# A change to a kernel

A Trainium2 kernel in raw Bass. Each change is traced through the code before it is run; then its result is given, and at the end why.

## The inputs

From the reference program:

~~~python
D_MODEL = 2048
BATCH = 1
SEQ = 256
DEPTH = 2
DEC_BATCH = 8
DEC_SEQ = 16
PAST_LEN = 128
CHUNK = 64
N_EVEN = (DEPTH + 1) // 2
N_ODD = DEPTH // 2
EPS = 1e-6
A_HEADS = 4
A_WIDTH = D_MODEL
A_HEAD_DIM = A_WIDTH // A_HEADS
GMLP_CHUNK = 128
B_HEADS = 8
B_DK = D_MODEL // B_HEADS
B_DV = D_MODEL // B_HEADS
B_WIDTH = B_HEADS * B_DV
ROPE_BASE = 10000.0
C_HEADS = 8
C_DK = D_MODEL // C_HEADS
C_DV = 2 * C_DK
C_WIDTH = C_HEADS * C_DV
GLA_RANK = 16
GLA_GATE_NORM = 16.0
GLA_BLOCK = 16
E_SPLITS = [A_WIDTH, A_WIDTH, A_WIDTH, B_HEADS * B_DK, B_HEADS * B_DK, B_WIDTH, B_WIDTH]
E_IN = sum(E_SPLITS)
E_MIX = A_WIDTH + B_WIDTH
O_SPLITS = [C_HEADS * C_DK, C_HEADS * C_DK, C_WIDTH, C_WIDTH, GLA_RANK]
O_IN = sum(O_SPLITS)
O_MIX = C_WIDTH
kernel_name = 'streaming_gmlp_retnet_gla_adaln'
_drawn_inputs = setup_inputs
def setup_inputs(seed: int = 0) -> dict:
    key = jax.random.key(seed)
    ks = jax.random.split(key, 24)
    f32 = jnp.float32
    nrm = lambda k, shape, s: jax.random.normal(k, shape, f32) * s
    return {
        'x_prompt': nrm(ks[0], (BATCH, SEQ, D_MODEL), 1.0),
        'x_sample': nrm(ks[1], (DEC_BATCH, DEC_SEQ, D_MODEL), 1.0),
        'state_ret': nrm(ks[2], (N_EVEN, DEC_BATCH, B_HEADS, B_DK, B_DV), B_DK ** -0.5),
        'state_gla': nrm(ks[3], (N_ODD, DEC_BATCH, C_HEADS, C_DK, C_DV), C_DK ** -0.5),
        'c_prompt': nrm(ks[4], (BATCH, D_MODEL), 1.0),
        'c_sample': nrm(ks[5], (DEC_BATCH, D_MODEL), 1.0),
        'norm_g': 1.0 + nrm(ks[6], (DEPTH, D_MODEL), 0.02),
        'w_mod': nrm(ks[7], (DEPTH, D_MODEL, 3 * D_MODEL), D_MODEL ** -0.5),
        'b_mod': nrm(ks[8], (DEPTH, 3 * D_MODEL), 0.02),
        'w_in_e': nrm(ks[9], (N_EVEN, D_MODEL, E_IN), D_MODEL ** -0.5),
        'gmlp_ln_g': 1.0 + nrm(ks[10], (N_EVEN, A_WIDTH), 0.02),
        'gmlp_ws': nrm(ks[11], (N_EVEN, A_HEADS, GMLP_CHUNK, GMLP_CHUNK), GMLP_CHUNK ** -0.5),
        'gmlp_bs': 1.0 + nrm(ks[12], (N_EVEN, A_HEADS, GMLP_CHUNK), 0.02),
        'ret_norm_g': 1.0 + nrm(ks[13], (N_EVEN, B_DV), 0.02),
        'w_out_e': nrm(ks[14], (N_EVEN, E_MIX, D_MODEL), E_MIX ** -0.5),
        'w_in_o': nrm(ks[15], (N_ODD, D_MODEL, O_IN), D_MODEL ** -0.5),
        'w_gk2': nrm(ks[16], (N_ODD, GLA_RANK, C_HEADS * C_DK), GLA_RANK ** -0.5),
        'b_gk': nrm(ks[17], (N_ODD, C_HEADS * C_DK), 0.02),
        'gla_norm_g': 1.0 + nrm(ks[18], (N_ODD, C_DV), 0.02),
        'w_out_o': nrm(ks[19], (N_ODD, O_MIX, D_MODEL), O_MIX ** -0.5),
        'final_g': 1.0 + nrm(ks[20], (D_MODEL,), 0.02),
    }
def setup_inputs(seed=0):
    import zlib
    import numpy as np
    out = dict(_drawn_inputs(seed))
    spreads = {}
    factors = {'gmlp_ln_g': 23.303,
     'gmlp_bs': 19.395,
     'ret_norm_g': 27.508,
     'b_gk': 4.852,
     'gla_norm_g': 100.645,
     'final_g': 23.025}
    for name, (base, spread) in spreads.items():
        noise = np.random.default_rng([zlib.crc32(name.encode()), seed]).standard_normal(out[name].shape)
        drawn = base * np.exp(spread * noise) if base else spread * noise
        out[name] = __import__('jax').numpy.asarray(drawn.astype(out[name].dtype))
    for name, factor in factors.items():
        out[name] = (out[name] * factor).astype(out[name].dtype)
    return out
~~~

## The kernel

This version passes the check below. Parts that the changes do not touch are left out, as marked.

~~~python
from contextlib import ExitStack
import numpy as np
import concourse.bass as bass
from concourse import mybir
from concourse.alu_op_type import AluOpType as ALU
F32 = mybir.dt.float32
F32R = mybir.dt.float32r
U8 = mybir.dt.uint8
ACT = mybir.ActivationFunctionType
P = 128
D = 2048
KT = D // P
NB = 8
LS = 16
NT = 3
NTOK = NT * P
SMP = 2 * P
W = 512
PAST = 128
A_HEADS, B_HEADS, C_HEADS = 4, 8, 8
# ... lines 21 to 31 left out
NSLOT = 4
GK = 2
LEAD = 16
# ... lines 35 to 46 left out
def build(nc, a, consts, outs):
    y_p, y_s, ret_p, ret_s, gla_p, gla_s, gmlp_v = outs
    gate_dram = nc.dram_tensor("gate_rows", [2, NC9, D], F32, kind="Internal").ap()
# ... lines 50 to 56 left out
    with ExitStack() as ctx:
# ... lines 58 to 63 left out
        acc = bank("acc", [P, NT, W])
# ... lines 65 to 67 left out
        raw = [sb(f"raw{j}", [P, GK, W]) for j in range(NSLOT)]
        whi = [sb(f"whi{j}", [P, GK, W], F32R) for j in range(NSLOT)]
        wlo = [sb(f"wlo{j}", [P, GK, W], F32R) for j in range(NSLOT)]
        hT = [sb("hT_hi", [P, KT, NTOK], F32R), sb("hT_lo", [P, KT, NTOK], F32R)]
# ... lines 72 to 75 left out
        modT = sb("modT", [P, 2 * KT, 10])
        cT = sb("cT", [P, KT, CROW], F32R)
# ... lines 78 to 98 left out
        cTf, cth = carve(10100, KT, NC9), carve(10244, KT, NC9)
        ws_nat, ws_diag = carve(512, A_HEADS, P), carve(1024, A_HEADS, P)
        wsT_all = carve(8704, A_HEADS, 2, P)
# ... lines 102 to 124 left out
        wlr_raw, koc = carve(C0 + 1410, KT, RANK), carve(C0 + 1410, DK)
# ... lines 126 to 138 left out
        flat = [t[:, :, :].rearrange("p a b -> p (a b)")[:, 0:KT * RANK].rearrange("p (k c) -> p k c", k=KT) for t in yT]
        wlr = flat
        out_tmp = {"gm": carve(5120, NT, W), "rt": carve(3216, NT, W), "gl": carve(2580, NT, W)}
        out_g = {"gm": carve(6656, 2, W), "rt": carve(5776, 2, W), "gl": carve(4116, 2, W)}
        names = """passed hi_ready lo_ready w_used acc_full const_in ws_in bs_in x_in c_in ident_done const_done
            cT_full th_done cT_done zero_done ws_zero ws_masked wsT_full wsT_done
            modsb_done sel_full sel_done ms_done rstd_done diag_done modT_done
            xT_full h_prompt h_done hT_hi_done hT_done
            ln_in wcur_done va_done va_out mix_full mix_done z_tanh y_done yb_full yb_hi yb_lo g_in x_added
# ... lines 148 to 152 left out
        raw_in = [sem(f"raw_in{j}") for j in range(NSLOT)]
# ... lines 154 to 158 left out
        def at_least(eng, sm, n):
            if not isinstance(n, int) or n > 0:
# ... lines 161 to 168 left out
        def walk(eng, e):
# ... lines 170 to 177 left out
            def out_panel(kind, ph, pn, before, last=False):
                kb, r, ai, yi, oi = {
                    "gm": (ph * 8, ph * 24 + (R_GM + 20), ph * 10 + (A_GM + 6), ph * 8 + (Y_GM + YB), ph * 4 + O_GM),
                    "rt": (ph * 8 + 16, ph * 20 + (R_RT + 16), ph * 12 + (A_RT + 8), ph * 8 + (Y_RT + YB), ph * 4 + O_RT),
                    "gl": (ph * 8, ph * 16 + (R_GL + 12), ph * 10 + (A_GL + 6), ph * 8 + (Y_GL + YB), ph * 4 + O_GL),
                }[kind]
                e["out"](kind, pn, kb, pn + r, pn + ai, yi, pn + oi, last, before)
            def out_panels(kind, ph, before):
                out_panel(kind, ph, 0, before)
                with eng.Fori(1, 4) as pn:
                    out_panel(kind, ph, pn, None)
            with eng.Fori(0, 2) as ph:
                gmlp_head(ph, 0, None)
                gmlp_head(ph, 1, ("gm", ph * 2, ph * 8 + Y_GM, 0))
                out_panels("gm", ph, ("gm", ph * 2 + 1, ph * 8 + (Y_GM + 4), 4))
# ... lines 193 to 208 left out
            with eng.Fori(1, 3) as pn:
                out_panel("gl", 3, pn, None)
# ... lines 211 to 225 left out
        def apart(eng):
            eng.sem_inc(s["passed"], 1)
# ... lines 228 to 233 left out
        def _(sp):
            def load(r, j, src):
                at_least(sp, s["lo_ready"], 4 * r + (j - 3))
                if not isinstance(r, int):
                    apart(sp)
# ... lines 239 to 243 left out
            def panel(r, src):
                for q in range(2):
                    for j in range(NSLOT):
# ... lines 247 to 250 left out
            def modulation(layer):
                def pair(mh):
                    for q in range(2):
                        for half in range(2):
                            for j in range(NSLOT):
# ... lines 256 to 263 left out
            def first_pair(pair):
                for q in range(2):
                    for half in range(2):
                        for j in range(NSLOT):
# ... lines 268 to 270 left out
            def gmlp(h, hh, r, ai, before):
                for q, part in enumerate((1, 0)):
                    for g in range(2 * NSLOT):
# ... lines 274 to 282 left out
            def ret(h, r, ai, oi, before):
                panel(r, two_projections(w_e, 3 * D, D, h))
                panel(r + 2, two_projections(w_e, 5 * D, D, h))
            def gla(h, r, ai, oi, before):
# ... lines 287 to 289 left out
            def out(kind, pn, kb, r, ai, yi, oi, last, before):
                layer = int(kind == "gl")
                for j in range(NSLOT):
                    load(r, j, wo[layer][:, bass.ds(kb + GK * j, GK), bass.ds(pn * W, W)])
# ... lines 294 to 306 left out
        def _(pool):
            def start():
                lead(pool, [s["x_added"], s["y_done"]])
# ... lines 310 to 312 left out
                pool.drain()
# ... lines 314 to 317 left out
                pool.memset(ws_diag, 0.0).then_inc(s["ws_zero"], 1)
                pool.dma_start(x[:, 0:2, :], a["x_prompt"][0].rearrange("(t p) d -> p t d", p=P)).then_inc(s["x_in"], 16)
                pool.dma_start(x[:, 2, :], a["x_sample"].rearrange("b l d -> (b l) d")).then_inc(s["x_in"], 16)
                pool.dma_start(ws_nat, a["gmlp_ws"][0].rearrange("h t s -> t h s")).then_inc(s["ws_in"], 16)
                pool.wait_ge(s["ws_zero"], 1)
                for b in range(NB):
                    pool.dma_start(ws_diag[LS * b:LS * b + LS, :, LS * b:LS * b + LS],
# ... lines 325 to 331 left out
            def modulation(layer):
                if layer == 0:
                    with pool.Fori(0, 2) as kind:
                        with pool.Fori(0, 2) as i:
                            mod_rows(0, kind * 2 + i, i)
                rsqrt(1 if layer == 0 else N_NORM_1)
                done = 0
                for i in range(2):
                    mh = 4 + i
                    mod_rows(layer, mh, i)
                    for q in range(2):
                        for k in range(done, (4, 8, 12, 16)[2 * i + q]):
                            pool.wait_ge(s["hT_hi_done"], layer * KT + k + 1)
                            pool.tensor_tensor(hT[1][:, k, :], hf[k % 2], hT[0][:, k, :].bitcast(F32),
                                               ALU.subtract).then_inc(s["hT_done"], 1)
# ... lines 347 to 350 left out
            def mod_rows(layer, mh, i):
                for q in range(2):
                    at_least(pool, s["sel_full"], mh * 2 + (12 * layer + q - 1) + LEAD)
                    apart(pool)
# ... lines 355 to 363 left out
            def gmlp(h, hh, r, ai, before):
                mod_rows(1, h, hh)
                at_least(pool, s["va_done"], h * NT + LEAD)
                apart(pool)
# ... lines 368 to 370 left out
                apart(pool)
# ... lines 372 to 374 left out
            def out(kind, pn, kb, r, ai, yi, oi, last, before):
                layer = int(kind == "gl")
# ... lines 377 to 379 left out
                if kind == "gl":
                    pool.wait_ge(s["pst_out"], kb * 4 + (16 * (B_HEADS + 2)))
                pool.wait_ge(acc_out[2], ai + LEAD)
                apart(pool)
                g = out_g[kind]
                pool.dma_start(g[:, 0, :], gate_dram[layer, 0, bass.ds(pn * W, W)].partition_broadcast(P))\
                    .then_inc(s["g_in"], 16)
                pool.dma_start(g[:, 1, :], gate_dram[layer, 1:NC9, bass.ds(pn * W, W)]
                               .rearrange("b (o n) -> b o n", o=1).to_broadcast([NB, LS, W])).then_inc(s["g_in"], 16)
                for t in range(NT):
                    pool.wait_ge(acc_out[t], ai + 1 + LEAD)
                    xs = x[:, t, bass.ds(pn * W, W)]
                    pool.tensor_tensor(xs, xs, out_tmp[kind][:, t, :], ALU.add).then_inc(s["x_added"], 1)
            def ret_setup():
                pool.wait_ge(s["x_added"], NT * O_RT + LEAD)
# ... lines 395 to 407 left out
            def st_free(uses):
                for c in range(NST):
                    pool.wait_ge(st_out[c], uses * 16)
                apart(pool)
# ... lines 412 to 414 left out
            def st_store(piece, dst, h, c, sc, n):
                pool.wait_ge(s["up_done"], sc * 2 + 2)
                apart(pool)
# ... lines 418 to 426 left out
            def ret(h, r, ai, oi, before):
# ... lines 428 to 430 left out
                apart(pool)
                spread_q(qkT[:, 0:KH, SMP:NTOK], h)
                pool.wait_ge(s["pst_done"], h + 1)
                apart(pool)
# ... lines 435 to 442 left out
            def gla_setup():
                pool.wait_ge(s["hT_done"], 2 * KT)
# ... lines 445 to 449 left out
            def gla(h, r, ai, oi, before):
# ... lines 451 to 453 left out
                apart(pool)
                spread_q(qd[:, :, SMP:NTOK], h)
                if not (isinstance(h, int) and h == C_HEADS - 1):
                    pool.wait_ge(s["gk_full"], h * KH + KH + LEAD)
                    apart(pool)
                    gate_weights(h + 1)
                pool.wait_ge(s["pst_done"], h * KH + (B_HEADS + KH))
                apart(pool)
                pool.dma_start(gla_p[0, 0, bass.ds(h, 1)].rearrange("o (k p) v -> p (o k) v", p=P), pstc)\
                    .then_inc(s["pst_out"], 16)
                for c in range(CH_GL):
                    st_store(gla_piece, gla_s[0], h, c, h * CH_GL + (N_RT + c), 2)
                    if 1 <= c <= NST:
                        pool.wait_ge(st_out[c - 1], h * 32 + 16 * (B_HEADS + 1))
                        apart(pool)
# ... lines 469 to 473 left out
            def finish():
                pool.wait_ge(s["x_added"], NT * 32 + LEAD)
                apart(pool)
# ... lines 477 to 482 left out
        def _(act):
            def split(r, j):
                jj, rr = (j + AHEAD) % NSLOT, r + (j + AHEAD) // NSLOT
                act.wait_ge(raw_in[jj], 32 * rr + 32)
                at_least(act, s["w_used"], 4 * r + j + LEAD)
                act.activation(whi[jj][:, :, :], raw[jj][:, :, :], ACT.Copy).then_inc(s["hi_ready"], 1)
            def splits(r):
                for j in range(NSLOT):
                    split(r, j)
            def start():
                lead(act, [s["modsb_done"]])
                act.wait_ge(s["cT_full"], 1)
                act.activation(cth, SC[:, 0:KT * NC9].rearrange("p (k c) -> p k c", k=KT), ACT.Tanh,
                               scale=0.5).then_inc(s["th_done"], 1)
                for j in range(AHEAD):
                    act.wait_ge(raw_in[j], 32)
                    act.activation(whi[j][:, :, :], raw[j][:, :, :], ACT.Copy).then_inc(s["hi_ready"], 1)
            def modulation(layer):
                if layer:
                    act.wait_ge(s["x_added"], NT * O_GL + LEAD)
                def panel_out(mh, q):
                    act.wait_ge(s["w_used"], mh * 16 + (4 * R_MOD[layer] + 8 * q + 8 + LEAD))
                    act.activation(modsb[q][0:CROW, :], T[q][0:CROW, :], ACT.Copy).then_inc(s["modsb_done"], 1)
                def gate_rows(mh, q):
                    act.wait_ge(s["sel_full"], mh * 2 + (12 * layer + q + 1) + LEAD)
                    at_least(act, gate_out[q], (mh - 4) * 16 + 32 * layer)
                    act.activation(gsb[q][0:NC9, :], OB[q][0:NC9, :], ACT.Copy).then_inc(s["sel_done"], 1)
                def pair(mh, gate, before):
                    for q in range(2):
                        last = (before, 1) if q == 0 else (mh, 0)
                        for g in range(2 * NSLOT):
                            split(mh * 4 + (R_MOD[layer] + 2 * q + g // NSLOT), g % NSLOT)
                            if g == 0 and last[0] is not None:
                                panel_out(*last)
                            if g == 3 and (gate if q else gate and mh == 5):
                                gate_rows(*last)
# ... lines 519 to 529 stand in the diff
                                prompt_block(x_block(n))
                def prompt_block(k):
                    if k < KT:
                        act.wait_ge(s["xT_full"], layer * KT + k + 1)
                        at_least(act, s["hT_done"], layer * KT + k - 1)
                        act.activation(hf[k % 2][:, 0:SMP], acc[:, k % 2, 0:SMP], ACT.Identity,
                                       scale=modT[:, KT + k, 0:1], bias=modT[:, k, 0:1]).then_inc(s["h_prompt"], 1)
                    if k:
# ... lines 538 to 544 stand in the diff
                    act.wait_ge(gate_out[q], 32 * (layer + 1))
            def turned(before, q0, wide=False):
                kind, h, yi, yb = before
                for q in (q0, q0 + 1):
                    src = turn_bank(q, wide)[:, 0:NTOK].rearrange("p (o n) -> p o n", o=1)
                    act.wait_ge(s["yb_full"], yi + (q + 1))
                    act.activation(yT[0][:, bass.ds(yb + q, 1), :],
                                   src, ACT.Copy, scale=0.5).then_inc(s["yb_hi"], 1)
            def ret_state(before):
                act.wait_ge(s["pst_full"], before[1] + 1)
                act.activation(pst, T[1][:, :].rearrange("p (k v) -> p k v", k=KH), ACT.Copy)\
                   .then_inc(s["pst_done"], 1)
            def gmlp(h, hh, r, ai, before):
                for q, (dst, a) in enumerate(((va, ai), (ug, ai + 1))):
                    rr = r + 4 * q
                    splits(rr)
                    splits(rr + 1)
                    if before and q == 0:
                        turned(before, 0)
                        turned(before, 2)
                        act.wait_ge(s["va_out"], before[1] * 16 + 16)
                    splits(rr + 2)
                    for j in range(3):
                        split(rr + 3, j)
                    for t in range(NT):
                        acc_ready(act, t, a, rr + 3, 2)
                        act.activation(dst[:, t, :], acc[:, t, :], ACT.Gelu_apprx_tanh).then_inc(acc_out[t], 1)
                    split(rr + 3, 3)
                    act.wait_ge(s["w_used"], 4 * rr + (16 + LEAD))
                    act.activation(modsb[q][0:CROW, :], OB[q][0:CROW, :], ACT.Copy).then_inc(s["modsb_done"], 1)
                splits(r + 8)
                splits(r + 9)
                for t in range(NT):
                    acc_ready(act, t, ai + 2, r + 9)
                    act.activation(wz[:, t, :], acc[:, t, :], ACT.Tanh, scale=0.5).then_inc(s["z_tanh"], 1)
            def out(kind, pn, kb, r, ai, yi, oi, last, before):
# ... lines 581 to 583 left out
                if kind == "rt" and before:
                    ret_state(before)
                split(r, 1)
                if kind != "rt" and before:
                    turned(before, 0, True)
                    turned(before, 2, True)
                    if kind == "gm":
                        act.wait_ge(s["va_out"], before[1] * 16 + 16)
                split(r, 2)
                if kind == "rt" and before:
# ... lines 594 to 596 left out
            def ret(h, r, ai, oi, before):
# ... lines 598 to 610 left out
                for t in range(NT):
                    acc_ready(act, t, ai, r + 1)
                    act.activation(qkr[:, t, :], acc[:, t, :], ACT.Copy).then_inc(acc_out[t], 1)
                split(r + 2, 0)
                split(r + 2, 1)
                for t in range(NT):
                    act.wait_ge(s["qkT_full"], h * NT + (t + 1))
                    if t == 0:
                        at_least(act, s["x_added"], oi * NT + LEAD)
# ... lines 620 to 624 left out
                for t in range(NT):
# ... lines 626 to 628 left out
                    act.activation(vb[:, t, :], acc[:, t, 0:DVB], ACT.Copy).then_inc(s["v_done"], 1)
                    act.activation(wb[:, t, :], acc[:, t, DVB:W], ACT.Tanh, scale=0.5).then_inc(s["z_tanh"], 1)
# ... lines 631 to 637 left out
            def gla(h, r, ai, oi, before):
# ... lines 639 to 643 left out
                act.drain()
                act.activation(ee, ee, ACT.Exp, scale=-1.0)
                act.drain()
# ... lines 647 to 654 left out
                for t in range(NT):
                    acc_ready(act, t, ai, r + 1)
                    act.activation(vc[:, t, :], acc[:, t, :], ACT.Copy).then_inc(acc_out[t], 1)
                act.wait_ge(s["dif_done"], h * 2 + 1)
                act.wait_ge(s["x_added"], oi * NT + LEAD)
# ... lines 660 to 666 left out
                act.drain()
# ... lines 668 to 693 left out
                for t in range(NT):
                    acc_ready(act, t, ai + 1, r + 3)
                    act.activation(vc[:, t, :], acc[:, t, :], ACT.Copy).then_inc(acc_out[t], 1)
# ... lines 697 to 700 left out
                for j in range(1, NSLOT):
                    split(r + 4, j)
                splits(r + 5)
                for t in range(NT):
# ... lines 705 to 707 left out
                    act.activation(wc[t], acc[:, t, :], ACT.Tanh, scale=0.5).then_inc(s["z_tanh"], 1)
# ... lines 709 to 718 left out
        def _(dve):
            def split(r, j):
                jj, rr = (j + AHEAD) % NSLOT, r + (j + AHEAD) // NSLOT
# ... lines 722 to 724 left out
            def splits(r):
                for j in range(NSLOT):
                    split(r, j)
            def start():
                lead(dve, [s["sel_done"], s["va_done"], s["mix_done"], s["sT_done"], s["o_done"], *acc_out])
                dve.wait_ge(s["zero_done"], 1)
                dve.tensor_copy(cT[:, :, :], zero.rearrange("p (a b) -> p a b", a=1).to_broadcast([P, KT, CROW]))
                dve.wait_ge(s["th_done"], 1)
                dve.scalar_tensor_tensor(out=cTf, in0=cth, scalar=1.0,
                                         in1=SC[:, 0:KT * NC9].rearrange("p (k c) -> p k c", k=KT),
                                         op0=ALU.add, op1=ALU.mult)
                dve.drain()
                dve.tensor_scalar(cT[:, :, 0:NC9], cTf, 0.5, None, ALU.mult)
                dve.drain()
# ... lines 739 to 745 left out
            def x_stats(q):
                for t in range(NT):
                    dve.bn_stats(stats[:, t, bass.ds(q, 1), :].rearrange("p o c -> p (o c)"),
                                 x[:, t, bass.ds(q * W, W)])
            def norm(pieces, src, n, scale=None):
                aggregate(pieces, src)
                dve.tensor_tensor(sq, mean_var[:, :, 0], mean_var[:, :, 0], ALU.mult)
                dve.drain()
                dve.tensor_tensor(ms, sq, mean_var[:, :, 1], ALU.add)
                dve.drain()
                if scale is not None:
                    dve.tensor_tensor(ms, ms, scale, ALU.mult)
                    dve.drain()
                dve.tensor_scalar(ms, ms, EPS, None, ALU.add).then_inc(s["ms_done"], 1)
                dve.wait_ge(s["rstd_done"], n + 1)
            def aggregate(pieces, src):
                if src is not None:
                    for t in range(NT):
                        for q in range(pieces):
                            dve.bn_stats(stats[:, t, q, :], src(t, q))
                dve.drain()
                for t in range(NT):
                    dve.bn_aggr(small[:, 2 * t:2 * t + 2], stats[:, t, 0:pieces, :])
                dve.drain()
            def modulation(layer):
                def layer_norm():
                    if layer == 0:
                        dve.wait_ge(s["ws_in"], 16 * (1 + NB))
                        dve.memset(ws_nat[0:64, :, 64:P], 0.0).then_inc(s["ws_masked"], 1)
                        dve.wait_ge(s["bs_in"], 16 * (1 + NB))
                        dve.drain()
                        norm(4, None, 0)
                    else:
                        dve.wait_ge(s["x_added"], NT * O_GL + LEAD)
                        x_stats(3)
                        norm(4, None, 1 + A_HEADS + B_HEADS)
                    dve.wait_ge(s["ident_done"], 1)
                    for t in range(NT):
                        last = dve.tensor_scalar(diag[:, t, :], ident[:, :], rstd[:, t:t + 1], None, ALU.mult)
                    last.then_inc(s["diag_done"], 1)
                def selected(mh, q):
                    dve.wait_ge(s["sel_full"], mh * 2 + (12 * layer + q + 1) + LEAD)
# ... lines 788 to 795 stand in the diff
                            split(mh * 4 + (R_MOD[layer] + 2 * q + g // NSLOT), g % NSLOT)
# ... lines 797 to 802 stand in the diff
                                                         in1=modT[:, KT:2 * KT, NC9:10].to_broadcast([P, KT, NC9]),
                                                         op0=ALU.add, op1=ALU.mult).then_inc(s["modT_done"], 1)
                                dve.drain()
                            n = 2 * NSLOT * (2 * (mh - 4) + q) + g if gate else 0
                            if gate and x_block(n) is not None:
                                sample_block(x_block(n))
                    if not gate:
                        dve.wait_ge(s["x_in"], 32)
                        x_stats(mh)
                def per_stream(k):
                    return modT[:, k, 1:NC9].rearrange("p (b o) -> p b o", o=1).to_broadcast([P, NB, LS])
                def sample_block(k):
                    dve.wait_ge(s["h_prompt"], layer * KT + k + 1)
                    hs = hf[k % 2][:, SMP:NTOK].rearrange("p (b l) -> p b l", b=NB)
                    dve.tensor_tensor(hs, acc[:, k % 2, SMP:NTOK].rearrange("p (b l) -> p b l", b=NB),
                                      per_stream(KT + k), ALU.mult)
                    dve.drain()
                    dve.tensor_tensor(hs, hs, per_stream(k), ALU.add).then_inc(s["h_done"], 1)
                modulation_loops(dve, pair, layer)
            def turned(before, q0, wide=False):
                kind, h, yi, yb = before
                for q in (q0, q0 + 1):
                    src = turn_bank(q, wide)[:, 0:NTOK].rearrange("p (o n) -> p o n", o=1)
                    dve.wait_ge(s["yb_hi"], yi + (q + 1))
                    dve.scalar_tensor_tensor(out=yT[1][:, bass.ds(yb + q, 1), :],
                                             in0=src, scalar=0.5,
                                             in1=yT[0][:, bass.ds(yb + q, 1), :].bitcast(F32),
                                             op0=ALU.mult, op1=ALU.subtract).then_inc(s["yb_lo"], 1)
            def silu(z0, th, z):
                for t in range(NT):
                    dve.wait_ge(s["z_tanh"], z0 + (t + 1))
# ... lines 834 to 839 left out
            def gmlp(h, hh, r, ai, before):
                dve.wait_ge(s["wsT_done"], 2)
                dve.drain()
                at_least(dve, s["mix_full"], h * NT + LEAD)
                dve.tensor_copy(wsT, wsT_all[:, bass.ds(h, 1), :, :].rearrange("p o i t -> p (o i) t"))
# ... lines 845 to 851 left out
                splits(r + 2)
                splits(r + 3)
                for t in range(NT):
                    dve.wait_ge(acc_out[t], ai + 1 + LEAD)
                aggregate(1, lambda t, q: va[:, t, :])
                dve.tensor_scalar(ms, mean_var[:, :, 1], EPS, None, ALU.add).then_inc(s["ms_done"], 1)
                dve.wait_ge(s["rstd_done"], h + 2)
                for t in range(NT):
                    dve.tensor_scalar(va[:, t, :], va[:, t, :], mean_var[:, t, 0:1], rstd[:, t:t + 1],
                                      ALU.subtract, ALU.mult)
                dve.drain()
                dve.wait_ge(s["ln_in"], h * 16 + 16)
                for t in range(NT):
                    dve.tensor_tensor(va[:, t, :], va[:, t, :], ln_g, ALU.mult).then_inc(s["va_done"], 1)
                splits(r + 4)
                mod_selected(h, 0)
                splits(r + 5)
                splits(r + 6)
                splits(r + 7)
                split(r + 8, 0)
                split(r + 8, 1)
                split(r + 8, 2)
                mod_selected(h, 1)
                split(r + 8, 3)
                for t in range(NT):
                    dve.wait_ge(s["mix_full"], h * NT + (t + 1) + LEAD)
                    dve.wait_ge(acc_out[t], ai + 2 + LEAD)
                    dve.scalar_tensor_tensor(out=ug[:, t, :], in0=(OB[0], OB[1], SC)[t][:, :],
                                             scalar=bs_cur[:, t // 2:t // 2 + 1], in1=ug[:, t, :],
                                             op0=ALU.add, op1=ALU.mult).then_inc(s["mix_done"], 1)
                splits(r + 9)
# ... lines 883 to 888 stand in the diff
                        ret_update(before, 1)
                    split(r, 1)
                    if kind == "rt" and before:
                        ret_update(before, 2)
                        ret_update(before, 3)
                        ret_norm(before)
                    if kind != "rt" and before:
                        turned(before, 0, True)
                        turned(before, 2, True)
                    split(r, 2)
# ... lines 899 to 909 stand in the diff
                    at_least(dve, s["x_added"], oi * NT + (t - 2) + LEAD)
                    dve.tensor_tensor(out_tmp[kind][:, t, :], acc[:, t, :], out_g[kind][:, t // 2, :], ALU.mult)\
                       .then_inc(acc_out[t], 1)
            def ret_update(before, c):
                for i in range(2):
                    dve.wait_ge(s["up_full"], before[1] * (2 * CH_RT) + (2 * c + i + 1))
                    half = state[c][:, W * i:W * i + W]
                    dve.scalar_tensor_tensor(out=half, in0=half, scalar=hc[:, HC_S:HC_S + 1], in1=T[i][:, :],
                                             op0=ALU.mult, op1=ALU.add).then_inc(s["up_done"], 1)
            def ret_norm(before):
                h = before[1]
                dve.wait_ge(s["o_full"], h * 2 + 2)
                def o_tile(t):
                    return OB[0][:, DVB * t:DVB * t + DVB] if t < 2 else OB[1][:, 0:DVB]
                norm(1, lambda t, q: o_tile(t), h + (1 + A_HEADS), hc[:, HC_Q2:HC_Q2 + NT])
                dve.tensor_tensor(fac, rstd, hc[:, HC_Q:HC_Q + NT], ALU.mult)
                dve.drain()
                for t in range(NT):
                    dve.scalar_tensor_tensor(out=onb[:, t, :], in0=o_tile(t), scalar=fac[:, t:t + 1], in1=ret_g,
                                             op0=ALU.mult, op1=ALU.mult).then_inc(s["o_done"], 1)
            def ret_setup():
                dve.wait_ge(s["rt_const"], 16 * 5)
                dve.tensor_copy(mask_u, mask01)
            def ret(h, r, ai, oi, before):
                split(r, 0)
                for c in range(CH_RT):
                    split(r + (c + 1) // NSLOT, (c + 1) % NSLOT)
                    if before:
                        ret_update(before, c)
                if before:
# ... lines 940 to 945 left out
                dve.drain()
                dve.tensor_copy(hc, hc_all[:, bass.ds(h, 1), :].rearrange("p o c -> p (o c)"))
                for t in range(NT):
                    dve.drain()
# ... lines 950 to 955 left out
                    dve.drain()
                    v4 = qkr[:, t, :].rearrange("p (q n) -> p q n", q=4)
                    dve.tensor_tensor(v4, v4, cs[:, t:t + 1, :].to_broadcast([P, 4, P]), ALU.mult)
                    dve.drain()
# ... lines 960 to 969 left out
                dve.drain()
# ... lines 971 to 978 left out
                silu(h * NT + Z_RT, lambda t: wb[:, t, :], lambda t: acc[:, t, DVB:W])
            def gla_setup():
                dve.wait_ge(s["lrw_hi"], 1)
                dve.tensor_tensor(wlr[1], wlr_raw, wlr[0].bitcast(F32), ALU.subtract).then_inc(s["lrw_done"], 1)
                dve.drain()
# ... lines 984 to 1005 left out
            def gla(h, r, ai, oi, before):
# ... lines 1007 to 1018 left out
                dve.drain()
                for kt in range(KH):
                    dve.tensor_tensor_scan(bb[:, kt, :], smask, ee[:, kt, :], 0.0, ALU.mult, ALU.add)
                dve.drain()
# ... lines 1023 to 1056 left out
                apart(dve)
                dve.copy_predicated(sTc, mask_u, SC[:, :]).then_inc(s["sT_done"], 1)
                split(r + 3, 3)
                for c in range(CH_GL):
                    split(r + 4 + c // NSLOT, c % NSLOT)
                    if c == CH_GL - 1:
                        silu(h * NT + Z_GL, lambda t: wc[t], lambda t: acc[:, t, :])
# ... lines 1064 to 1075 left out
            def finish():
                dve.wait_ge(s["x_added"], NT * 32 + LEAD)
                x_stats(3)
# ... lines 1079 to 1086 left out
        def _(pe):
            def mm(out, lhsT, rhs, start=True, stop=True):
                return pe.matmul(out, lhsT, rhs, start=start, stop=stop, skip_group_check=True)
            def granule(r, j, lhs, k0, first, last, ai):
                pe.wait_ge(s["lo_ready"], 4 * r + (j + 1))
                for t in range(NT):
                    if first:
                        at_least(pe, acc_out[t], ai + LEAD)
                    for k in range(GK):
                        a_hi, a_lo = (part[:, k0 + k, P * t:P * t + P] for part in lhs)
                        mm(acc[:, t, :], a_hi, whi[j][:, k, :], first and k == 0, False)
                        mm(acc[:, t, :], a_hi, wlo[j][:, k, :], False, False)
                        ins = mm(acc[:, t, :], a_lo, whi[j][:, k, :], False, last and k == GK - 1)
# ... lines 1100 to 1102 left out
            def project(r, ai, steps={}):
                for g in range(2 * NSLOT):
                    granule(r + g // NSLOT, g % NSLOT, hT, GK * g, g == 0, g == 2 * NSLOT - 1, ai)
                    if g in steps:
                        steps[g]()
            def start():
# ... lines 1109 to 1111 left out
                for k in range(KT):
                    ins = pe.transpose(SC[:, NC9 * k:NC9 * k + NC9], crow[0:NC9, P * k:P * k + P], ident[0:NC9, 0:NC9])
                ins.then_inc(s["cT_full"], 1)
                pe.wait_ge(s["const_in"], 16)
            def modulation(layer):
                pe.wait_ge(s["cT_done"], 1)
                def select(mh, q, gate):
                    pe.wait_ge(s["modsb_done"], mh * 2 + (12 * layer + q + 1) + LEAD)
                    pe.wait_ge(rows_in[q], mh * 32 + (6 * layer + 1) * 32)
                    at_least(pe, s["sel_done"], mh * 2 + (12 * layer + q - 1) + LEAD)
                    if gate:
                        ins = mm(OB[q][0:NC9, :], sel[0:NROW, 0:NC9], modsb[q][0:NROW, :])
                    else:
                        for c in range(4):
                            ins = mm(OB[q][:, 10 * c:10 * c + 10], modsb[q][0:NROW, P * c:P * c + P], sel[0:NROW, :])
                    ins.then_inc(s["sel_full"], 1)
                def pair(mh, gate, before):
                    for q in range(2):
                        for g in range(2 * NSLOT):
                            r, j = mh * 4 + (R_MOD[layer] + 2 * q + g // NSLOT), g % NSLOT
                            pe.wait_ge(s["lo_ready"], 4 * r + (j + 1))
                            if g == 0:
                                at_least(pe, s["modsb_done"], mh * 2 + (12 * layer + q - 1) + LEAD)
                            for k in range(GK):
                                kk = GK * g + k
                                mm(T[q][0:CROW, :], cT[:, kk, :], whi[j][:, k, :], kk == 0, False)
                                ins = mm(T[q][0:CROW, :], cT[:, kk, :], wlo[j][:, k, :], False, kk == KT - 1)
                            ins.then_inc(s["w_used"], 1)
                            if g == 2 and q == 0 and before is not None:
                                select(before, 1, gate and mh == 5)
                            if g == 2 and q == 1:
                                select(mh, 0, gate)
# ... lines 1144 to 1155 stand in the diff
                                turn_x(x_block(n))
                def turn_x(k):
                    pe.wait_ge(s["diag_done"], layer + 1)
                    at_least(pe, s["h_done"], layer * KT + k - 1)
                    for t in range(NT):
                        ins = mm(acc[:, k % 2, P * t:P * t + P], x[:, t, P * k:P * k + P], diag[:, t, :])
# ... lines 1162 to 1168 stand in the diff
                y, z0 = y_of[kind]
                if q0 and not wide:
                    pe.wait_ge(s["yb_lo"], yi + q0)
                if q0 == 0:
                    pe.wait_ge(s["y_done"], h * NT + (z0 + LEAD))
                    if kind == "rt":
                        pe.wait_ge(s["up_done"], h * (2 * CH_RT) + 2 * CH_RT)
                    if kind == "gl":
                        pe.wait_ge(s["up_done"], h * (2 * CH_GL) + (2 * N_RT + 2 * CH_GL))
                for q in (q0, q0 + 1):
                    for t in range(NT):
                        ins = pe.transpose(turn_bank(q, wide)[:, P * t:P * t + P], y[:, t, P * q:P * q + P], ident[:, :])
                    ins.then_inc(s["yb_full"], 1)
            def turned(before):
                kind, h, yi, yb = before
                pe.wait_ge(s["yb_lo"], yi + (2 if kind == "rt" else 4))
            def end_steps(before, at):
                if not before:
                    return {}
                return {at: lambda: turn_out(before, 0), at + 1: lambda: turn_out(before, 2),
                        at + 2: lambda: turned(before)}
            def gmlp(h, hh, r, ai, before):
# ... lines 1191 to 1196 stand in the diff
                            pe.wait_ge(s["mix_done"], h * NT + LEAD)
                            pe.wait_ge(s["sel_done"], h * 2 + (12 + LEAD))
                        for k in range(GK):
                            kk = GK * g + k
                            mm(OB[q][0:CROW, :], cT[:, kk, :], whi[j + 1][:, k, :], kk == 0, False)
                            ins = mm(OB[q][0:CROW, :], cT[:, kk, :], wlo[j + 1][:, k, :], False, kk == KT - 1)
                        ins.then_inc(s["w_used"], 1)
                        if g in steps:
                            steps[g]()
                def select(q):
                    pe.wait_ge(s["modsb_done"], h * 2 + (12 + q + 1) + LEAD)
                    pe.wait_ge(rows_in[q], h * 32 + 7 * 32)
                    for c in range(4):
                        ins = mm(SC[:, 40 * q + 10 * c:40 * q + 10 * c + 10], modsb[q][0:NROW, P * c:P * c + P],
                                 sel[0:NROW, :])
                    ins.then_inc(s["sel_full"], 1)
                both(0, end_steps(before, 2))
                both(1, {0: lambda: select(0)})
                def mix():
                    pe.wait_ge(s["va_done"], h * NT + NT + LEAD)
                    pe.wait_ge(s["sel_done"], h * 2 + 14 + LEAD)
                    pe.wait_ge(s["wcur_done"], h + 1)
                    at_least(pe, s["mix_done"], h * NT + LEAD)
                    for t in range(NT):
                        mm((OB[0], OB[1], SC)[t][:, :], wsT[:, t // 2, :], va[:, t, :]).then_inc(s["mix_full"], 1)
                project(r + 8, ai + 2, {0: lambda: select(1), 3: mix})
            def out(kind, pn, kb, r, ai, yi, oi, last, before):
                for g in range(NSLOT):
                    granule(r, g, yT, GK * g, g == 0, g == NSLOT - 1, ai)
                    if before and kind == "rt":
# ... lines 1227 to 1279 left out
                                 vb[g0:g0 + 32, 2, :])
                    ins.then_inc(s["up_full"], 1)
            def ret(h, r, ai, oi, before):
                if before:
                    project(r, ai, {0: lambda: ret_prompt(before), 1: lambda: ret_piece(before, 0),
                                    2: lambda: ret_piece(before, 1), 3: lambda: ret_piece(before, 2),
                                    4: lambda: ret_piece(before, 3), 6: lambda: turn_out(before, 0),
                                    7: lambda: turned(before)})
                else:
                    project(r, ai)
                def turn(t):
                    pe.wait_ge(s["rot_done"], h * NT + (t + 1))
                    if t == 2:
                        pe.wait_ge(s["qkT_done"], h * NT + 1)
                    for q in range(4):
                        ins = pe.transpose(T[t % 2][:, P * q:P * q + P], qkr[:, t, P * q:P * q + P], ident[:, :])
                    ins.then_inc(s["qkT_full"], 1)
                def first_turns():
                    turn(0)
                    turn(1)
                def scores():
                    pe.wait_ge(s["qkT_done"], h * NT + NT)
                    at_least(pe, s["sT_done"], h + LEAD)
                    for k0, q0, n, c0 in ((0, 0, 256, 0), (128, 128, 128, 256), (256, 256, 128, 384)):
                        for kt in range(KH):
                            ins = mm(SC[:, c0:c0 + n], qkT[:, KH + kt, k0:k0 + P], qkT[:, kt, q0:q0 + n],
                                     kt == 0, kt == KH - 1)
                    ins.then_inc(s["sc_full"], 1)
                project(r + 2, ai + 1, {1: first_turns, 2: lambda: turn(2), 5: scores})
            def gla_setup():
# ... lines 1310 to 1315 stand in the diff
                ins.then_inc(s["lrT_full"], 1)
                pe.wait_ge(s["lrT_done"], 1)
            def gla(h, r, ai, oi, before):
                def gates():
                    pe.wait_ge(s["gkw_in"], h * 32 + 32)
                    pe.wait_ge(s["o_done"], h * NT + B_HEADS * NT + LEAD)
                    for kt in range(KH):
                        mm(OB[kt][:, 0:NTOK], gkw[0:RANK + 1, P * kt:P * kt + P], lrT[0:RANK + 1, :])\
                            .then_inc(s["gk_full"], 1)
                project(r, ai, {1: gates, **end_steps(before, 2)})
                def turn(t):
                    pe.wait_ge(acc_out[t], ai + 1 + LEAD)
                    if t == 2:
                        pe.wait_ge(s["qkT_done"], h * NT + (B_HEADS * NT + 1))
                    for q in range(4):
                        ins = pe.transpose(T[t % 2][:, P * q:P * q + P], vc[:, t, P * q:P * q + P], ident[:, :])
                    ins.then_inc(s["qkT_full"], 1)
                def first_turns():
                    turn(0)
                    turn(1)
                def block_scores(key, query, k0, k1, q0, q1, c0):
                    row = k0 % P
                    for kt in range(KH):
                        ins = mm(SC[row:row + k1 - k0, c0:c0 + q1 - q0], key[:, kt, k0:k1], query[:, kt, q0:q1],
                                 kt == 0, kt == KH - 1)
                    return ins
                def diagonal():
                    pe.wait_ge(s["dec_done"], h * 5 + 1)
                    for t in range(2):
                        for i in range(4):
                            k0 = P * t + 32 * i
# ... lines 1347 to 1453 left out
def kernel(**inputs):
# ... lines 1455 to 1458 left out
    def dram_in(name, array):
        array = np.ascontiguousarray(array)
        arrays[name] = array
        return nc.dram_tensor(name, array.shape, mybir.dt.from_np(array.dtype), kind="ExternalInput").ap()
    args = {n: dram_in(f"in_{n}", inputs[n]) for n in _INS}
    consts = {n: dram_in(f"const_{n}", v) for n, v in shape_constants().items()}
    outs = [nc.dram_tensor(f"out_{i}", s, F32, kind="ExternalOutput").ap() for i, s in enumerate(_OUTS)]
# ... lines 1466 to 1468 left out
~~~

## The check

Each version is built for the chip and then run in the instruction-level simulator with its race detector on. The run must end, and the outputs must be finite and agree with the reference within bounds. A version can fail by a data race, a semaphore race, a deadlock, NaN or inf, wrong values, a read of memory that it has not written, or a refusal by the build. The simulator fills memory that was never written with NaN and refuses most reads of bytes that still belong to an earlier tile.

## Change 1, to the kernel above

~~~diff
--- before.py
+++ after.py
@@ -519,11 +519,13 @@
                             if not gate:
                                 continue
                             n = 2 * NSLOT * (2 * (mh - 4) + q) + g
-                            if layer == 0 and n in (2, 4):
-                                act.wait_ge(s["wsT_full"], n // 2)
-                                act.activation(wsT_all[:, :, n // 2 - 1, :],
+                            if layer == 0 and n in (10, 12):
+                                act.wait_ge(s["wsT_full"], n // 2 - 4)
+                                act.activation(wsT_all[:, :, n // 2 - 5, :],
                                                acc[:, 2, :].rearrange("p (h t) -> p h t", h=A_HEADS),
                                                ACT.Copy).then_inc(s["wsT_done"], 1)
+                            if n == 31:
+                                panel_out(5, 1)
                             if x_block(n) == 0:
                                 act.wait_ge(s["modT_done"], layer + 1)
                             if x_block(n) is not None:
@@ -538,7 +540,6 @@
                         act.wait_ge(s["h_done"], layer * KT + k)
                         act.activation(hT[0][:, k - 1, :], hf[(k - 1) % 2], ACT.Copy).then_inc(s["hT_hi_done"], 1)
                 modulation_loops(act, pair, layer)
-                panel_out(5, 1)
                 gate_rows(5, 1)
                 prompt_block(KT)
                 for q in range(2):
@@ -788,8 +789,6 @@
                     dve.tensor_copy(modT[:, bass.ds(mh * 8 + 4 * q, 4), :],
                                     OB[q][:, 0:40].rearrange("p (c n) -> p c n", c=4)).then_inc(s["sel_done"], 1)
                 def pair(mh, gate, before):
-                    if gate and mh == 4:
-                        layer_norm()
                     for q in range(2):
                         last = (before, 1) if q == 0 else (mh, 0)
                         for g in range(2 * NSLOT):
@@ -797,6 +796,7 @@
                             if g == 3 and last[0] is not None and not (gate if q else gate and mh == 5):
                                 selected(*last)
                             if g == 3 and gate and mh == 4 and q == 0:
+                                layer_norm()
                                 dve.drain()
                                 dve.scalar_tensor_tensor(out=modT[:, KT:2 * KT, 0:NC9], in0=modT[:, KT:2 * KT, 0:NC9],
                                                          scalar=1.0,
@@ -883,6 +883,11 @@
                 silu(h * NT, lambda t: wz[:, t, :], lambda t: acc[:, t, :])
             def out(kind, pn, kb, r, ai, yi, oi, last, before):
                 split(r, 0)
+                if kind != "gm" and not (isinstance(pn, int) and pn == 0):
+                    dve.drain()
+                    dve.wait_ge(s["x_added"], oi * NT + LEAD)
+                    apart(dve)
+                    x_stats(pn - 1)
                 if not last:
                     if kind == "rt" and before:
                         ret_update(before, 0)
@@ -899,11 +904,6 @@
                     if kind == "rt" and before:
                         turned(before, 0, True)
                     split(r, 3)
-                if kind != "gm" and not (isinstance(pn, int) and pn == 0):
-                    dve.drain()
-                    dve.wait_ge(s["x_added"], oi * NT + LEAD)
-                    apart(dve)
-                    x_stats(pn - 1)
                 dve.wait_ge(s["g_in"], oi * 32 + 32)
                 for t in range(NT):
                     acc_ready(dve, t, ai, r)
@@ -1144,12 +1144,12 @@
                             if not gate:
                                 continue
                             n = 2 * NSLOT * (2 * (mh - 4) + q) + g
-                            if layer == 0 and n in (0, 2):
+                            if layer == 0 and n in (8, 10):
                                 pe.wait_ge(s["ws_masked"], 1)
-                                if n:
+                                if n == 10:
                                     pe.wait_ge(s["wsT_done"], 1)
                                 for h in range(A_HEADS):
-                                    ins = pe.transpose(acc[:, 2, P * h:P * h + P], (ws_nat, ws_diag)[n // 2][:, h, :],
+                                    ins = pe.transpose(acc[:, 2, P * h:P * h + P], (ws_nat, ws_diag)[n // 2 - 4][:, h, :],
                                                        ident[:, :])
                                 ins.then_inc(s["wsT_full"], 1)
                             if x_block(n) is not None:
@@ -1162,7 +1162,8 @@
                     ins.then_inc(s["xT_full"], 1)
                 modulation_loops(pe, pair, layer)
                 select(5, 1, True)
-                pe.wait_ge(s["hT_done"], KT * (layer + 1))
+                pe.wait_ge(s["hT_done"], KT * layer + KT // 2)
+                pe.wait_ge(s["h_done"], KT * (layer + 1))
             y_of = {"gm": (ug, NT), "rt": (onb, Z_RT + NT), "gl": (onc, Z_GL + NT)}
             def turn_out(before, q0, wide=False):
                 kind, h, yi, yb = before
@@ -1191,6 +1192,8 @@
                 def both(q, steps):
                     for g in range(2 * NSLOT):
                         rr, j = r + (4 * q + g // 2), 2 * (g % 2)
+                        if q == 0 and g == NSLOT:
+                            pe.wait_ge(s["hT_done"], KT)
                         granule(rr, j, hT, GK * g, g == 0, g == 2 * NSLOT - 1, ai + q)
                         pe.wait_ge(s["lo_ready"], 4 * rr + (j + 2))
                         if g == 0 and q == 0:
@@ -1310,6 +1313,8 @@
                 pe.wait_ge(s["lrw_done"], 1)
                 pe.wait_ge(s["o_done"], NT * B_HEADS + LEAD)
                 for k in range(KT):
+                    if k == KT // 2:
+                        pe.wait_ge(s["hT_done"], 2 * KT)
                     for n, (hp, wp) in enumerate(((0, 0), (0, 1), (1, 0))):
                         ins = mm(OB[1][0:RANK, 0:NTOK], wlr[wp][:, k, :], hT[hp][:, k, :],
                                  k == 0 and n == 0, k == KT - 1 and n == 2)
~~~

### Trace

1. Hunks in order.
- ACT `pair`: the two `wsT_all` copies move from n = 2, 4 to n = 10, 12 (bank `acc[:, 2]`, `wsT_full`, `wsT_done`). `panel_out(5, 1)` is called at n = 31 (`T[1]`, `modsb[1]`, `modsb_done`).
- ACT after the loops: the old `panel_out(5, 1)` goes.
- DVE `pair`: `layer_norm()` moves from the head of mh = 4 to n = 3 (`ws_masked`, `ms_done`, `rstd_done`, `diag_done`).
- DVE `out`: drain, `x_added` wait and `x_stats(pn - 1)` move from behind the splits to behind `split(r, 0)` (`stats`, `x`).
- PE `pair`: the ws transposes move from n = 0, 2 to n = 8, 10.
- PE end of modulation: the full `hT_done` wait becomes KT*layer + 8, plus `h_done` KT*(layer+1).
- PE `both`: a wait `hT_done` KT at q = 0, g = 4.
- PE `gla_setup`: a wait `hT_done` 2*KT at k = 8.

2. Indices of the ws move. On PE, n // 2 - 4 gives 0 at n = 8 (`ws_nat`) and 1 at n = 10 (`ws_diag`). On ACT, n = 10 waits `wsT_full` 1 and writes index 0; n = 12 waits 2 and writes index 1. DVE's `gmlp` later asks `wsT_done` 2. The pairing is unchanged.

3. Can the ws exchange lock? PE n = 8 waits `ws_masked`, set by DVE at n = 3. PE n = 10 first runs `select(4, 0, gate)`, which needs `modsb_done` from `panel_out(4, 0)` at ACT n = 8, and then waits `wsT_done` 1 from ACT n = 10. ACT n = 10 needs its `split`, whose `w_used` count asks only for granules before n = 10, and `wsT_full` 1 from PE n = 8. ACT n = 12 needs PE n = 10. Every edge points backwards. `acc[:, 2]` is a bank of its own: `turn_x` writes only `acc[:, k % 2]`, and the second transpose waits for the first copy.

Whether the longer life of `ws_nat` (512 to 1023) and `ws_diag` (1024 to 1535) meets another carve cannot be read off: the carve of `hf` is left out.

4. `layer_norm` at n = 3. DVE does its split, then `selected(3, 1)` in layer 0, which needs PE's `select(3, 1)` at n = 2, then `norm`, which waits `rstd_done` from Pool. Is Pool free to answer? Its earlier `mod_rows(0, 3, 1)` waits `sel_full` 6 + LEAD, met by `select(2, 1)` in the mh = 3 pair. After `rsqrt`, Pool runs `mod_rows(layer, 4, 0)`; its rows are first needed by `select(4, 0)` at PE n = 10. So Pool is not late.

Does an x block wait for `diag_done` too soon? ACT already waits `modT_done` at block 0, and DVE gives that at n = 3 after a split fed by ACT's split n = 3. Block 0 therefore cannot stand before n = 3 in the starting version without a lock. At n = 3 or later, PE's wait for `diag_done` is met by DVE's n = 3 work, which does not need PE's n = 3 turn. The `dve.drain()` and the `modT` scaling still follow `layer_norm`. In layer 1 the `x_added` wait and `x_stats(3)` travel with it.

5. `panel_out(5, 1)` at n = 31. The wait is 5*16 + 4*R_MOD + 16 + LEAD, the count after PE's n = 31 matmuls. Could PE be waiting for ACT there? PE's granule 31 was split ahead of time, and an x turn at n = 30 asks only `h_done` of block k - 2, already served by ACT. So PE reaches it.

Is `modsb[1]` free? Its last reader, `select(4, 1)` at n = 18, was awaited by ACT in `gate_rows(4, 1)` at n = 19. The increments stay in order: 4's two, then (5, 0) at n = 24, then this one, 12 + LEAD. `select(5, 1)` waits that value.

6. The weakened wait at the end of PE's modulation. What did the old wait cover? First, `acc`: `granule` of the next phase writes `acc[:, 0]` and `acc[:, 1]` with start. `h_done` 16 means all sixteen `sample_block` calls read their bank, and each waited `h_prompt`, so ACT's read is done too. `acc[:, 2]`: ACT's copy at n = 12 precedes its `panel_out(5, 1)`, whose `modsb_done` PE awaited; the Trainium skill's PSUM page says the ScalarE queue is strict FIFO, and the later `h_prompt` increments stand behind the copy as well.

Second, `hT`: `hT_done` 8 means k = 0..7 in both parts, since Pool's subtraction reads `hT[0]` after `hT_hi_done`. In `both(0)`, g = 0..3 read k = 0..7; g = 4 waits 16 and reads k = 8 on. In later heads 16 is already reached.

7. Third, `OB[1]`: `gate_rows(5, 1)` still reads it on ACT, and `prompt_block(KT)` comes after that read. The old full `hT_done` covered this; `h_done` does not, because `h_prompt` of block 15 precedes `gate_rows(5, 1)`. Is there a race of PE's next `OB` write against that read?

In layer 0 the first `OB` write in `both(0)` stands behind `pe.wait_ge(s["sel_done"], h * 2 + (12 + LEAD))`. For h = 0 that is eight `selected` plus four `gate_rows`, the last one included. Closed.

In layer 1, `gla_setup` writes `OB[1][0:RANK, 0:NTOK]` after `lrw_done` and `o_done` only, and at k = 0 the new wait has not come yet. `lrw_done` comes from DVE after `lrw_hi`, on data from `wlr_raw`. Pool's `gla_setup` begins with `pool.wait_ge(s["hT_done"], 2 * KT)`, so if it is what fills `wlr_raw`, whose load is in left-out lines, `lrw_done` already implies block 15's subtraction, hence ACT's `prompt_block(KT)` and `gate_rows(5, 1)` before it. An ACT-made `lrw_hi` gives the same order, since ACT's program has left modulation by then. The race closes, through left-out lines of which only the ends are printed.

8. Fourth, buffers ACT may overwrite early: `va` is written only after `acc_ready` at the end of rr + 3, behind PE's g = 4 wait for `hT_done` 16. Pool's reads of `hf` are over by then. Could the g = 4 wait lock? Pool's k = 15 needs ACT's `prompt_block(KT)`, which needs DVE's block 15 and PE's `select(5, 1)`, both before PE's `gmlp`. No cycle.

9. `x_stats` earlier in `out`. The wait `oi * NT + LEAD` asks for all adds of earlier panels. Pool's adds for pn - 1 need `acc_out` of that panel, which DVE gave at the end of its previous `out`, plus gate loads and store waits that belong to earlier work. They do not need the current panel's splits 1 to 3, so holding those splits back locks nothing.

Does `stats` clash with `ret_norm(before)` in the same call? `before` is given only at pn = 0, where `x_stats` is skipped. The block stood outside `if not last` before and still runs for the last panel. `drain` still precedes it.

10. Weighing. No printed line gives a cycle, a missing wait or a wrong index. The riskiest new access is PE's early `OB[1]` write in `gla_setup`, closed by ACT's `lrw_hi` behind `lrw_done`; in layer 0 the `sel_done` 12 + LEAD wait does it. What remains open is the unseen carve of `hf` against the ws buffers. The forecast is a pass.

Verdict before the run: it passes the check (chance of passing: 84 in 100).

### Result

The version passed the check.

## Why change 1 passed

A near version failed with a data race:

~~~text
PsumBankConflict: PSUM bank conflict (core 0): PE WRITE(acc) and the earlier DVE READ(acc) both use PSUM bank 0, partitions 0-31, and nothing orders them: the earlier instruction is DVE instruction #162 and engine PE is only synchronized with DVE instructions through #160.
Prior Instruction I-8301 : DVE TensorTensor wait:S[h_prompt]>=15 out=[dt.float32@work_set+2816:[[10646, 128], [1, 128]]] in=[dt.float32@acc_set+256:[[1536, 128], [1, 128]], dt.float32@modT_set+301:[[320, 128], [1, 8], [0, 16]]] op=AluOpType.mult 
[cut]
~~~

From that version to this one:

~~~diff
--- before.py
+++ after.py
@@ -1164,4 +1164,5 @@
                 select(5, 1, True)
                 pe.wait_ge(s["hT_done"], KT * layer + KT // 2)
+                pe.wait_ge(s["h_done"], KT * (layer + 1))
             y_of = {"gm": (ug, NT), "rt": (onb, Z_RT + NT), "gl": (onc, Z_GL + NT)}
             def turn_out(before, q0, wide=False):
~~~

The place that could most easily have broken is the end of PE's `modulation`. The change weakens `hT_done` to `KT * layer + KT // 2`, so PE may start the next phase while later x blocks are still being normalised. Those blocks are read out of `acc[:, k % 2]` by ACT (`prompt_block`) and DVE (`sample_block`), and the next `granule` writes `acc[:, 0]` and `acc[:, 1]`.

The added `pe.wait_ge(s["h_done"], KT * (layer + 1))` keeps this right: each `sample_block` increments `h_done` after its drained read of the bank, and it waited for `h_prompt`, which ACT raises when its own read completes.

The near version lacks exactly this line. Its message names PE's write of `acc` in bank 0 against DVE's `TensorTensor` waiting `h_prompt>=15`: layer 0, k = 14, bank 14 % 2 = 0, offset 256 = `SMP`. PE was synchronized only through DVE #160, the read being #162.

The deciding rule is the message's: same bank and partitions on two engines need an order. The Trainium skill's PSUM page agrees, calling it a `PSUM_COLLISION` error per bank and quadrant.

Another part of what the old wait covered, `hT` for k = 8 to 15, is restored by `hT_done` KT at g = `NSLOT` in `both` and 2 * KT at k = `KT // 2` in `gla_setup`.

On a chip. No chip run of this version is shown, and a pass in the simulator leaves that open.

The trace in hindsight. The forecast was right. Step 6 decided it, naming the `acc` banks and `h_done` 16, the very line the near version lacks.

Step 7's order for `OB[1]` in `gla_setup` rested on left-out lines (what fills `wlr_raw`, where `lrw_hi` is raised), as it said. Step 3 left the carve of `hf` open; the message puts that `hf` output at `work_set+2816`, and the pass shows no clash with `ws_nat` or `ws_diag` in the simulated run. Step 9's claim that `before` comes only at pn = 0 is printed for the `gm` panels and the `pn` loops, while other calls are left out. The pass settles these doubts for the simulator only.

To carry over. When a wait on a late product is weakened to let an engine start early, list every buffer and PSUM bank the old wait covered, and check that each, reads by other engines included, is still covered by some wait before its first reuse.
